# A change to a kernel

A Trainium2 kernel in Tile. Each change is traced through the code before it is run; then its result is given, and at the end why.

## The inputs

From the reference program:

~~~python
D_MODEL = 1024
BATCH = 1
SEQ = 512
DEPTH = 2
GRID_W = 64
NORM_EPS = 1e-6
NA_HEADS = 8
NA_HEAD_DIM = 64
NA_WIDTH = NA_HEADS * NA_HEAD_DIM
NA_KH_MAX = 8
NA_KW = 16
SSD_D_INNER = D_MODEL
SSD_HEAD_DIM = 64
SSD_HEADS = SSD_D_INNER // SSD_HEAD_DIM
SSD_GROUPS = 4
SSD_STATE = 128
SSD_CONV = 4
SSD_CHUNK = 128
SSD_CONV_DIM = SSD_D_INNER + 2 * SSD_GROUPS * SSD_STATE
DT_MIN = 0.001
DT_MAX = 0.1
EVEN_SPLITS = [NA_WIDTH, 2 * NA_WIDTH, 3 * NA_WIDTH,
               3 * NA_WIDTH + SSD_D_INNER,
               3 * NA_WIDTH + SSD_D_INNER + SSD_CONV_DIM]
EVEN_IN_WIDTH = 3 * NA_WIDTH + SSD_D_INNER + SSD_CONV_DIM + 2 * SSD_HEADS
EVEN_MIX_WIDTH = NA_WIDTH + SSD_D_INNER
GQA_HEADS = 16
GQA_KV_HEADS = 4
GQA_HEAD_DIM = 64
GQA_Q_WIDTH = GQA_HEADS * GQA_HEAD_DIM
GQA_KV_WIDTH = GQA_KV_HEADS * GQA_HEAD_DIM
ODD_IN_WIDTH = GQA_Q_WIDTH + 2 * GQA_KV_WIDTH
ROPE_THETA = 10000.0
Q_BLOCK = 128
FFN_HIDDEN = -(-8 * D_MODEL // (3 * 256)) * 256
N_ODD = DEPTH // 2
~~~

The reference program's inputs, by name, type and shape:

~~~text
x: float32 [1, 512, 1024]
even_mix_norm: float32 [1, 1024]
even_w_in: float32 [1, 1024, 4640]
na_q_norm: float32 [1, 64]
na_k_norm: float32 [1, 64]
na_rel_bias: float32 [1, 8, 15, 31]
ssd_conv_w: float32 [1, 4, 2048]
ssd_conv_b: float32 [1, 2048]
ssd_dt_bias: float32 [1, 2, 16]
ssd_A_log: float32 [1, 2, 16]
ssd_D: float32 [1, 16]
ssd_out_norm: float32 [1, 1024]
even_w_out: float32 [1, 1536, 1024]
odd_mix_norm: float32 [1, 1024]
odd_w_qkv: float32 [1, 1024, 1536]
gqa_q_norm: float32 [1, 64]
gqa_k_norm: float32 [1, 64]
odd_w_out: float32 [1, 1024, 1024]
ffn_norm: float32 [2, 1024]
ffn_w13: float32 [2, 1024, 5632]
ffn_w2: float32 [2, 2816, 1024]
~~~

## The kernel

This version passes the check below. Parts that the changes do not touch are left out, as marked.

~~~python
from contextlib import ExitStack
import numpy as np
import concourse.bass as bass
import concourse.tile as tile
from concourse import mybir
from concourse._compat import with_exitstack
F32 = mybir.dt.float32
F32R = mybir.dt.float32r
AF = mybir.ActivationFunctionType
ALU = mybir.AluOpType
AX = mybir.AxisListType
PSUM = bass.MemoryType.PSUM
DRAM = bass.MemoryType.DRAM
P = 128
S = 512
D = 1024
KB = D // P
EPS = 1e-6
GRID_W = 64
ROWS = S // GRID_W
NA_H = 8
NA_KW = 16
HD = 64
SSD_H = 16
SSD_G = 4
RG = SSD_H // SSD_G
NCH = 4
FFN_HIDDEN = 2816
HB = FFN_HIDDEN // P
GQ_H = 16
GQ_KV = 4
NEG = -1.0e30
NA_WIN = ((0, 1), (1, 2), (2, 3), (0, 3))
W2_SPLIT = (8, 8, 6)
NSLOT = 12
SCRATCH = 1024
SHIFT = 72
PB, HLB = 6, 4
WARM = 10
WR, WH, WL = 2, 3, 3
LNEXP = "natural_log_exp_and_others"
_VEC = [("g_even", 8), ("g_ffn0", 8), ("g_odd", 8), ("g_ffn1", 8), ("conv_w", 64), ("conv_b", 16),
        ("out_norm", 8), ("dskip", 8), ("na_q", 1), ("na_k", 1), ("gq_q", 2), ("gq_k", 2),
        ("a_log", 32), ("dt_b", 32)]
VOFF = {}
_o = 0
for _n, _w in _VEC:
    VOFF[_n] = _o
    _o += _w
NVEC = _o
_CST = [("ident", 128), ("ones", 128), ("le", 128), ("ge", 128), ("bo64", 128), ("bo32", 128), ("sel", 2)]
COFF = {}
_o = 0
for _n, _w in _CST:
    COFF[_n] = _o
    _o += _w
NCST = _o
@with_exitstack
def encoder_kernel(ctx: ExitStack, tc: tile.TileContext, xt, vec, cst, rope, nab, w_v, w_qk, w_dt, w_ssd,
                   w_o0, w_t0, w_fa, w_fb, w_kv, w_gv, w_gq, w_o1, out):
    nc = tc.nc
    V, A, G, T = nc.vector, nc.scalar, nc.gpsimd, nc.tensor
    kp = ctx.enter_context(tc.tile_pool(name="kp", bufs=1))
    xpool = ctx.enter_context(tc.tile_pool(name="xpool", bufs=KB))
    sp = ctx.enter_context(tc.tile_pool(name="sp", bufs=NSLOT))
    xgpool = ctx.enter_context(tc.tile_pool(name="xgpool", bufs=2 * KB))
    wsp = ctx.enter_context(tc.tile_pool(name="wsp", bufs=1))
    sm = ctx.enter_context(tc.tile_pool(name="sm", bufs=3))
    dp = ctx.enter_context(tc.tile_pool(name="dp", bufs=1, space=DRAM))
    pp = ctx.enter_context(tc.tile_pool(name="pp", bufs=1, space=PSUM))
    V.memset(sm.tile([P, SHIFT], F32, name="shift", tag="shift", bufs=1)[:, 0:1], 0.0)
    BANKS = {"p": 2, "x": 1, "s": 2, "t": 2, "c": 1}
    turns = {"p": ["p", "p", "x"]}
    def bank(name, tag="p"):
        if tag in turns:
            turns[tag].append(turns[tag].pop(0))
            tag = turns[tag][-1]
        return pp.tile([P, S], F32, name=name, tag=f"p{tag}", bufs=BANKS[tag])
    def slot(name, dt=F32):
        return sp.tile([P, S], dt, name=name, tag="s")
    def xslot(name, dt=F32):
        return xpool.tile([P, S], dt, name=name, tag="x")
    def xgslot(name):
        return xgpool.tile([P, S], F32R, name=name, tag="xg")
    def laner(pool):
        def lane(name, tag, bufs, dt=F32, cols=S):
            return pool.tile([P, cols], dt, name=name, tag=tag, bufs=bufs)
        return lane
    def small(name, cols, bufs=3, parts=P, dt=F32):
        return sm.tile([parts, cols], dt, name=name, tag=f"sm_{name}", bufs=bufs)
    def f(ap):
        return ap.bitcast(F32)
    cstt = kp.tile([P, NCST], F32, name="cstt")
    vect = kp.tile([P, NVEC], F32, name="vect")
    epst = kp.tile([P, 1], F32, name="epst")
    V.memset(epst, EPS)
    def cs(n, w=None):
        o = COFF[n]
        return cstt[:, o:o + (w or dict(_CST)[n])]
    def vc(n, i=0, w=1):
        o = VOFF[n] + i
        return vect[:, o:o + w]
    ident, ones = cs("ident"), cs("ones")
    ones_r = kp.tile([P, P], F32R, name="ones_r")
    def sum_rows(ps, sq, name, eng=V):
        hi, lo = slot(f"{name}_qh", F32R), slot(f"{name}_ql", F32R)
        A.activation(hi, sq, AF.Copy)
        eng.tensor_tensor(lo, sq, f(hi), ALU.subtract)
        T.matmul(ps, ones_r, lo, start=True, stop=False)
        T.matmul(ps, ones_r, hi, start=False, stop=True)
    def load_w(src, cols, name, eng=None):
        hi = wsp.tile([P, 1024], F32R, name=f"{name}_h", tag="wh", bufs=WH)
        lo = wsp.tile([P, 1024], F32R, name=f"{name}_l", tag="wl", bufs=WL)
        raw = wsp.tile([P, 1024], F32, name=f"{name}_r", tag="wr", bufs=WR)[:, 0:cols]
        nc.sync.dma_start(raw, src)
        A.activation(hi[:, 0:cols], raw, AF.Copy)
        (eng or V).tensor_tensor(lo[:, 0:cols], raw, f(hi)[:, 0:cols], ALU.subtract)
        return hi, lo
    def mm3(ps, w, wc, x, xc, first, last, wn=P):
        (wh, wl), (xh, xl) = w, x
        a, b = slice(wc, wc + wn), xc
        T.matmul(ps, wl[:, a], xh[:, b], start=first, stop=False)
        T.matmul(ps, wh[:, a], xl[:, b], start=False, stop=False)
        T.matmul(ps, wh[:, a], xh[:, b], start=False, stop=last)
    ALL = slice(0, S)
    def stream(blocks, ahead):
        ws = []
        for n, (_, matmuls) in enumerate(blocks):
            while len(ws) < min(len(blocks), n + 1 + ahead):
                ws.append(blocks[len(ws)][0]())
            yield from matmuls(ws[n])
    def project(ps, src, xg, name, eng=None):
        w = load_w(src, 1024, name, eng)
        for k in range(KB):
            mm3(ps, w, k * P, xg[k], ALL, k == 0, k == KB - 1)
    def prep(xt, g, name, mk=xgslot):
        hi, lo = mk(f"{name}_xh"), mk(f"{name}_xl")
        A.activation(hi, xt, AF.Copy, scale=g)
        V.scalar_tensor_tensor(lo, xt, g, f(hi), ALU.mult, ALU.subtract)
        return hi, lo
    def accsq(acc, xt, name, eng=V):
        if acc is None:
            acc = slot(f"{name}_acc")
            A.activation(acc, xt, AF.Square)
            return acc
        sq = slot(f"{name}_sq")
        A.activation(sq, xt, AF.Square)
        eng.tensor_tensor(acc, acc, sq, ALU.add)
        return acc
    def rsqrt_wide(ps, inv, name):
        m = slot(f"{name}_m")
        A.activation(m, ps, AF.Identity, scale=inv, bias=epst)
        return rsqrt_tile(m, name)
    def rsqrt_tile(m, name):
        r = slot(f"{name}_r")
        t = slot(f"{name}_t")
        A.activation(r, m, AF.Ln)
        A.activation(r, r, AF.Exp, scale=-0.5)
        A.activation(t, r, AF.Square)
        V.tensor_tensor(t, t, m, ALU.mult)
        V.tensor_scalar(t, t, -0.5, 1.5, ALU.mult, ALU.add)
        V.tensor_tensor(r, r, t, ALU.mult)
        return r
    def rsqrt_small(m, r, t):
        A.activation(r, m, AF.Ln)
        A.activation(r, r, AF.Exp, scale=-0.5)
        V.tensor_tensor(t, r, r, ALU.mult)
        V.tensor_tensor(t, t, m, ALU.mult)
        V.tensor_scalar(t, t, -0.5, 1.5, ALU.mult, ALU.add)
        V.tensor_tensor(r, r, t, ALU.mult)
    def bcast_rstd(acc, name):
        ps = bank(f"{name}_ss", "c")
        sum_rows(ps, acc, name)
        return rsqrt_wide(ps, 1.0 / D, name)
    res = [None] * KB
    def even_mixer(lp):
        lane = laner(lp)
        def mixslot(name):
            return lane(name, "mix", 20, F32R)
# ... lines 180 to 183 left out
        for _ in range(WARM):
# ... lines 185 to 188 left out
        for n in range(2):
            t = lp.tile([P, 6, S], F32R, name=f"early{n}", tag="grp", bufs=3)
            early += [t[:, i] for i in range(6)]
        early += [mixslot(f"early{n}") for n in range(12, 16)]
        for k in range(KB):
# ... lines 194 to 196 left out
            if kk == 0:
                vws.append(wsp.tile([P, 1024], F32, name=f"wv{c}_r", tag="wr", bufs=WR))
# ... lines 199 to 204 left out
        for k in range(KB):
            c, kk = k // 2, k % 2
            xe.append(prep(res[k], vc("g_even", k), f"e{k}", lambda name: early.pop(0)))
            if kk == 0:
                wh = wsp.tile([P, 1024], F32R, name=f"wv{c}_h", tag="wh", bufs=WH)
                wl = wsp.tile([P, 1024], F32R, name=f"wv{c}_l", tag="wl", bufs=WL)
# ... lines 211 to 248 left out
        def v3(t):
            return t.rearrange("p (a h) -> p a h", a=4)
        def pi(t):
            return t.rearrange("p (r g c) -> p g r c", r=8, g=8, c=8)
        def cols(t):
            return t.rearrange("p (g r c) -> p g r c", r=8, g=8, c=8)
        xn = []
        def normalise(k):
            t = slot(f"n{k}")
            V.tensor_tensor(pi(t), cols(res[k]), cols(rstd), ALU.mult)
            xn.append(prep(t, vc("g_even", k), f"n{k}"))
        HALF = slice(0, 64), slice(64, 128)
        def qk_matmuls(w, name):
            qk_bank.append(bank(name))
            for k in range(KB):
                mm3(qk_bank[-1], w, k * P, xe[k], ALL, k == 0, k == KB - 1)
                yield
# ... lines 266 to 310 left out
        qk, qk_bank = {}, []
        def qk_blocks(b):
            yield lambda: load_w(w_qk[b], 1024, f"wq{b}"), lambda w: q_block(w, b)
            yield lambda: load_w(w_qk[4 + b], 1024, f"wk{b}"), lambda w: k_block(w, b)
        ctx_n = [None] * 4
# ... lines 316 to 347 left out
        def na_transposes(h):
            sts, pts = na[h], []
            for j in range(2):
                pt = bank(f"npt{h}_{j}", "t")
                for a in range(4):
                    c0 = (a % 2) * 256 + j * P
                    T.transpose(pt[:, a * P:(a + 1) * P], sts[a // 2][:, c0:c0 + P], ident)
                t = lane(f"nps{h}_{j}", "n", 8)
                if j:
                    V.tensor_copy(t, pt)
                else:
                    A.activation(t, pt, AF.Copy)
                pts.append(t)
            na[h] = pts
# ... lines 362 to 376 left out
        W = NCH * 32
# ... lines 378 to 380 left out
        cumd = dp.tile([2, 16, S], F32, name="cumd")
        ecumd = dp.tile([2, 16, S], F32, name="ecumd")
        def d3v(t):
            return t.rearrange("p (c h) -> p c h", c=NCH)
        def dt_path():
            dps = bank("dps")
            raw = wsp.tile([P, 1024], F32, name="wdt_r", tag="wr", bufs=WR)[:, 0:S]
            wdt = wsp.tile([P, 1024], F32R, name="wdt_h", tag="wh", bufs=WH)[:, 0:KB * 96]
            raw = raw.rearrange("p (k n) -> p k n", k=KB)
            w3 = wdt.rearrange("p (k n) -> p k n", k=KB)
            nc.sync.dma_start(raw, w_dt.rearrange("p (k n) -> p k n", k=KB))
            A.activation(w3[:, :, 32:96], raw, AF.Copy)
            V.tensor_tensor(w3[:, :, 0:32], raw[:, :, 0:32], f(w3[:, :, 32:64]), ALU.subtract)
            for k in range(KB):
                T.matmul(dps[0:64], wdt[:, k * 96 + 32:k * 96 + 96], xn[k][1], start=k == 0, stop=False)
                T.matmul(dps[0:64], wdt[:, k * 96:k * 96 + 64], xn[k][0], start=False, stop=k == KB - 1)
            dr = slot("dtr")
            dtmp = slot("dtmp")
            A.activation(dtmp[0:32], dps[32:64], AF.Copy)
            V.tensor_tensor(dr[0:32], dps[0:32], dtmp[0:32], ALU.add)
            d1, d2, d3, d4 = (dtmp[:, i * W:(i + 1) * W] for i in range(4))
            aa = d1
# ... lines 403 to 405 left out
            V.tensor_tensor(d3v(d1), d3v(dtp[:, 0:W]), vc("dt_b", 0, 32).unsqueeze(1).to_broadcast([P, NCH, 32]),
                            ALU.add)
            V.tensor_scalar(d2, d1, -1.0, None, ALU.mult)
            V.tensor_tensor(d2, d1, d2, ALU.max)
            A.activation(d2, d2, AF.Exp, scale=-1.0)
            V.tensor_scalar(d3, d2, 2.0, None, ALU.add)
            V.reciprocal(d3, d3)
            V.tensor_tensor(d2, d2, d3, ALU.mult)
            V.tensor_tensor(d3, d2, d2, ALU.mult)
            V.tensor_scalar(d4, d3, 2.0 / 17.0, None, ALU.mult)
            for n in (15, 13, 11, 9, 7, 5, 3):
                V.scalar_tensor_tensor(d4, d4, 2.0 / n, d3, ALU.add, ALU.mult)
            V.scalar_tensor_tensor(d4, d4, 2.0, d2, ALU.add, ALU.mult)
            V.scalar_tensor_tensor(dt, d1, 0.0, d4, ALU.max, ALU.add)
            A.activation(ea, vc("a_log", 0, 32), AF.Exp)
            V.scalar_tensor_tensor(d3v(aa), d3v(dt), -1.0, ea.unsqueeze(1).to_broadcast([P, NCH, 32]),
                                   ALU.mult, ALU.mult)
            cps = bank("cps", "t")
            T.matmul(cps[:, 0:64], cs("le"), d3v(aa)[:, :, 0:16], start=True, stop=True)
            T.matmul(cps[:, 64:128], cs("ge"), d3v(aa)[:, :, 16:32], start=True, stop=True)
            T.matmul(cps[:, 128:256], ones, aa, start=True, stop=True)
            for d in range(2):
                V.tensor_copy(d3v(cum)[:, :, d * 16:(d + 1) * 16],
                              cps[:, d * 64:(d + 1) * 64].rearrange("p (c h) -> p c h", c=NCH))
            V.tensor_scalar(ncum, cum, -1.0, None, ALU.mult)
            V.tensor_tensor(wst, cps[:, 128:256], cum, ALU.subtract)
            A.activation(wst, wst, AF.Exp)
            V.tensor_tensor(wst, wst, dt, ALU.mult)
# ... lines 434 to 443 left out
            A.activation(er[0:32], ctp[0:32], AF.Exp)
            nc.sync.dma_start(cumd.rearrange("d h n -> (d h) n"), cr[0:32])
            nc.sync.dma_start(ecumd.rearrange("d h n -> (d h) n"), er[0:32])
        ssd_out = [None] * 8
        def conv(ps, cb, o):
            A.activation(o, ps, AF.Identity, scale=vc("conv_w", cb * 4 + 2), bias=vc("conv_b", cb))
            for j in (0, 1, 3):
                a, b = max(0, 2 - j), min(S, S + 2 - j)
                V.scalar_tensor_tensor(o[:, a:b], ps[:, a + j - 2:b + j - 2], vc("conv_w", cb * 4 + j), o[:, a:b],
                                       ALU.mult, ALU.add)
        def ssd_blocks(g):
            gt = lp.tile([P, 6, S], F32, name=f"grp{g}", tag="grp", bufs=3)
            conv_cols = (8 + g, 12 + g, 2 * g, 2 * g + 1)
            def matmuls(w, i):
                ps = bank(f"g{g}_{i}")
                for k in range(KB):
                    mm3(ps, w, k * P, xn[k], ALL, k == 0, k == KB - 1)
                    yield
                if i > 3:
                    A.activation(gt[:, i], ps, AF.Copy)
                else:
                    conv(ps, conv_cols[i], gt[:, i])
                if i == 3:
                    si = A.activation(gt, gt, AF.Silu)
                    with tc.issue_after(si.ins):
                        with tc.high_priority():
                            A.preload_act_table_set(LNEXP)
                    ready[g] = gt
            for i in (4, 5, 0, 1, 2, 3):
                yield (lambda i=i: load_w(w_ssd[g * 6 + i], 1024, f"w{g}_{i}", V if g == 0 else G)), lambda w, i=i: matmuls(w, i)
        ready = {}
        def c4(t):
            return t.rearrange("p (c l) -> p c l", c=NCH)
        def ssd_group(g, gt):
            bT, cT, xT, zs = gt[:, 0], gt[:, 1], (gt[:, 2], gt[:, 3]), (gt[:, 4], gt[:, 5])
            ps = bank(f"bt{g}", "t")
            for c in range(NCH):
                T.transpose(ps[:, c * P:(c + 1) * P], bT[:, c * P:(c + 1) * P], ident)
            btok = slot(f"btok{g}")
            A.activation(btok, ps, AF.Copy)
            xtok = []
            for i in range(2):
                ps = bank(f"xt{g}_{i}", "t")
                for c in range(NCH):
                    T.transpose(ps[:, c * P:(c + 1) * P], xT[i][:, c * P:(c + 1) * P], ident)
                t = slot(f"xtok{g}_{i}")
                A.activation(t, ps, AF.Copy)
                xtok.append(t)
            ps = bank(f"cb{g}", "t")
            for c in range(NCH):
                T.matmul(ps[:, c * P:(c + 1) * P], bT[:, c * P:(c + 1) * P], cT[:, c * P:(c + 1) * P],
                         start=True, stop=True)
            cbl, cbg = slot(f"cbl{g}"), slot(f"cbg{g}")
            for t, n in ((cbl, "le"), (cbg, "ge")):
                V.tensor_tensor(c4(t), c4(ps), cs(n).unsqueeze(1).to_broadcast([P, NCH, P]), ALU.mult)
            xw = []
            for d in range(2):
                for i in range(2):
                    t = xslot(f"xw{g}_{d}_{i}")
                    h0 = d * 16 + g * RG + 2 * i
                    (V if d == 0 else G).tensor_tensor(t.rearrange("p (c h e) -> p c h e", c=NCH, h=2),
                                    xtok[i].rearrange("p (c h e) -> p c h e", c=NCH, h=2),
                                    d3v(wst)[:, :, h0:h0 + 2].unsqueeze(3).to_broadcast([P, NCH, 2, HD]), ALU.mult)
                    xw.append(t)
            H = lane(f"H{g}", "hs", 1, cols=3 * S).rearrange("p (n d h e) -> p n d h e", n=3, d=2, h=RG)
            for n in range(3):
                sps = bank(f"st{g}_{n}", "s")
                for d in range(2):
                    c = (n, 3 - n)[d]
                    for i in range(2):
                        o = d * 256 + i * P
                        T.matmul(sps[:, o:o + P], btok[:, c * P:(c + 1) * P],
                                 xw[2 * d + i][:, c * P:(c + 1) * P], start=True, stop=True)
                s5 = sps.rearrange("p (d h e) -> p d h e", d=2, h=RG)
                if n == 0:
                    A.activation(H[:, 0], s5, AF.Copy)
                    continue
                V.tensor_tensor(H[:, n], H[:, n - 1],
                                dec[:, n - 1, :, g * RG:(g + 1) * RG].unsqueeze(3).to_broadcast([P, 2, RG, HD]),
                                ALU.mult)
                V.tensor_tensor(H[:, n], H[:, n], s5, ALU.add)
            ys = []
            for i in range(2):
                yd = bank(f"yd{g}_{i}", "c")
                es = []
                for hh in range(2):
                    h = g * RG + 2 * i + hh
                    m = lane(f"m{h}", "n", 8)
                    cf, cbk = lane(f"cf{h}", "n", 8), lane(f"cb{h}", "n", 8)
                    e = cf
                    nc.sync.dma_start(cf, cumd[0, h:h + 1, :].to_broadcast([P, S]))
                    nc.sync.dma_start(cbk, cumd[1, h:h + 1, :].to_broadcast([P, S]))
                    em, mm = hh == 1, i == 1
                    def per_chunk(t):
                        return t[:, :, 16 + h:17 + h].to_broadcast([P, NCH, P])
                    if mm:
                        mb = lane(f"mb{h}", "n", 8)
                        G.tensor_tensor(c4(mb), c4(cbg), per_chunk(d3v(dt)), ALU.mult)
                    if em:
                        G.tensor_tensor(c4(cbk), c4(cbk), per_chunk(d3v(cum)), ALU.subtract)
                    for c in range(NCH):
                        cc = slice(c * P, (c + 1) * P)
                        jf, jb = c * 32 + h, c * 32 + 16 + h
                        A.activation(m[:, cc], cbl[:, cc], AF.Copy, scale=dt[:, jf:jf + 1])
                        if not mm:
                            V.scalar_tensor_tensor(m[:, cc], cbg[:, cc], dt[:, jb:jb + 1], m[:, cc],
                                                   ALU.mult, ALU.add)
                        A.activation(e[:, cc], cf[:, cc], AF.Identity, bias=ncum[:, jf:jf + 1])
                        if not em:
                            V.scalar_tensor_tensor(e[:, cc], cbk[:, cc], cum[:, jb:jb + 1], e[:, cc],
                                                   ALU.subtract, ALU.min)
                    if mm:
                        V.tensor_tensor(m, m, mb, ALU.add)
                    if em:
                        V.tensor_tensor(e, e, cbk, ALU.min)
                    A.activation(e, e, AF.Exp)
                    V.tensor_tensor(e, e, m, ALU.mult)
                    es.append(e)
                for c in range(NCH):
                    for hh, e in enumerate(es):
                        T.matmul(yd[64 * hh:64 * hh + 64, c * P:(c + 1) * P],
                                 xtok[i][:, c * P + hh * 64:c * P + hh * 64 + 64], e[:, c * P:(c + 1) * P],
                                 start=True, stop=True)
                y = slot(f"y{g}_{i}")
                V.scalar_tensor_tensor(yd, xT[i], vc("dskip", 2 * g + i), yd, ALU.mult, ALU.add)
                for d in range(2):
                    yo = bank(f"yo{g}_{i}_{d}", "t")
                    ec = lane(f"ec{g}_{i}_{d}", "nb", 2)
                    for hh in range(2):
                        h = g * RG + 2 * i + hh
                        nc.sync.dma_start(ec[64 * hh:64 * hh + 64, :], ecumd[d, h:h + 1, :].to_broadcast([64, S]))
                    for n in range(3):
                        c = n + 1 if d == 0 else 2 - n
                        T.matmul(yo[:, c * P:(c + 1) * P], H[:, n, d, 2 * i:2 * i + 2], cT[:, c * P:(c + 1) * P],
                                 start=True, stop=True)
                    rng = slice(P, S) if d == 0 else slice(0, 3 * P)
                    V.tensor_tensor(ec[:, rng], yo[:, rng], ec[:, rng], ALU.mult)
                    V.tensor_tensor(yd[:, rng], yd[:, rng], ec[:, rng], ALU.add)
                V.tensor_tensor(y, yd, zs[i], ALU.mult)
                ys.append(y)
            gs = bank(f"gs{g}", "s")
            sqs = [slot(f"gsq{g}_{i}") for i in range(2)]
            for i in range(2):
                A.activation(sqs[i], ys[i], AF.Square)
            V.tensor_tensor(sqs[0], sqs[0], sqs[1], ALU.add)
            sum_rows(gs, sqs[0], f"gs{g}")
            r = rsqrt_wide(gs, 1.0 / 256, f"gn{g}")
            for i in range(2):
                yn = slot(f"yn{g}_{i}")
                V.tensor_tensor(cols(yn), pi(ys[i]), pi(r), ALU.mult)
                ssd_out[2 * g + i] = prep(yn, vc("out_norm", 2 * g + i), f"so{g}_{i}",
                                          mixslot if g < 3 else xgslot)
        blocks = [t for b in range(4) for t in qk_blocks(b)] + list(ssd_blocks(0))
        fill = stream(blocks, 1)
        quota = (12, 12, 10, 10, 8, 8, 6, 6, 6, 6)
        steps = [0]
        def run(n):
            for _ in range(n):
                next(fill, None)
                steps[0] += 1
                if steps[0] == 96:
                    dt_path()
        run(32)
        for i in range(10):
            n = quota[i]
            cuts = (0, (n + 2) // 3, (2 * n + 2) // 3, n)
            if i < 8:
                while steps[0] < 16 * (i // 2 + 1) + 1:
                    run(1)
                na_scores(i)
            run(cuts[1])
            if i >= 2:
                na_values(i - 2)
            run(cuts[2] - cuts[1])
            if 1 <= i < 9:
                na_transposes(i - 1)
            run(cuts[3] - cuts[2])
        for g in range(SSD_G):
            if g:
                fill = stream(list(ssd_blocks(g)), 1)
            for _ in fill:
                pass
            ssd_group(g, ready[g])
        mix = ctx_n + ssd_out
        for k in range(KB):
            res[k] = xslot(f"xr{k}")
            nc.sync.dma_start(res[k], xt[k])
        for o in range(KB):
            ps = bank(f"oA{o}")
            for k, n in ((0, 5), (5, 5)):
                w = load_w(w_o0[o, :, k * P:(k + n) * P], n * P, f"wo{o}_{k}", G)
                for kk in range(n):
                    mm3(ps, w, kk * P, mix[k + kk], ALL, k + kk == 0, k + kk == 9)
            V.tensor_tensor(res[o], res[o], ps, ALU.add)
        tail(w_t0, mix[10:], "t0")
    def tail(src, blocks, name):
        ws = [load_w(src[i], 1024, f"w{name}_{i}") for i in range(2)]
        for o in range(KB):
            ps = bank(f"{name}_{o}")
            for k in range(2):
                mm3(ps, ws[o // 4], (o % 4 * 2 + k) * P, blocks[k], ALL, k == 0, k == 1)
            V.tensor_tensor(res[o], res[o], ps, ALU.add)
    def prep_all(gname, name):
        return [prep(res[k], vc(gname, k), f"{name}{k}") for k in range(KB)]
    def sumsq(name, eng=G):
        acc = None
        for k in range(KB):
            acc = accsq(acc, res[k], name, eng)
        return acc
    def ffn(layer, gname, hp):
        hlane = laner(hp)
        turns["f"] = ["p", "s", "t", "x", "s", "t", "p"]
        def fbank(name):
            return bank(name, "f")
        xg = prep_all(gname, f"f{layer}")
        hb = []
        rstd = None
        for i in range(HB):
            gp, up = fbank(f"fg{layer}_{i}"), fbank(f"fu{layer}_{i}")
            project(gp, w_fa[layer, 2 * i], xg, f"wfg{layer}_{i}")
            project(up, w_fa[layer, 2 * i + 1], xg, f"wfu{layer}_{i}")
            if i == 0:
                rstd = bcast_rstd(sumsq(f"f{layer}", V), f"fr{layer}")
            g, s = slot(f"g{layer}_{i}"), slot(f"s{layer}_{i}")
            V.tensor_tensor(g, gp, rstd, ALU.mult)
            A.activation(s, g, AF.Silu)
            V.tensor_tensor(g, up, rstd, ALU.mult)
            V.tensor_tensor(g, g, s, ALU.mult)
            hi, lo = hlane(f"hh{layer}_{i}", "h", 2 * HB, F32R), hlane(f"hl{layer}_{i}", "h", 2 * HB, F32R)
            A.activation(hi, g, AF.Copy)
            V.tensor_tensor(lo, g, f(hi), ALU.subtract)
            hb.append((hi, lo))
        for o in range(KB):
            ps = fbank(f"fo{layer}_{o}")
            k0 = 0
            for j, n in enumerate(W2_SPLIT):
                w = load_w(w_fb[layer, o, :, k0 * P:(k0 + n) * P], n * P, f"wf2{layer}_{o}_{j}")
                for k in range(n):
                    mm3(ps, w, k * P, hb[k0 + k], ALL, k0 + k == 0, k0 + k == HB - 1)
                k0 += n
            V.tensor_tensor(res[o], res[o], ps, ALU.add)
            if layer == 1:
                nc.sync.dma_start(out[o], res[o])
    def odd_mixer(op):
        lane = laner(op)
# ... lines 689 to 693 left out
        def rope_tabs(gn, name, scale=1.0):
            tabs = []
            for tab, gi in ((cost, 0), (sint, 1), (sint, 0), (cost, 1)):
                t = slot(f"{name}_tab")
                V.tensor_scalar(t, tab, vc(gn, gi), scale, ALU.mult, ALU.mult)
                tabs.append(t)
            return tabs
        def rotate(pa, pb, tabs, name):
            outs = []
            for n, (ta, tb, op) in enumerate(((tabs[0], tabs[1], ALU.subtract), (tabs[2], tabs[3], ALU.add))):
                a, b = slot(f"{name}_ra{n}"), slot(f"{name}_rb{n}")
                V.tensor_tensor(a, pa, ta, ALU.mult)
                V.tensor_tensor(b, pb, tb, ALU.mult)
                V.tensor_tensor(a, a, b, op)
                outs.append(a)
            return outs
        def sslot(name):
            return slot(name, F32R)
        def split(t, name, mk=sslot, eng=V):
            hi, lo = mk(f"{name}_sh"), mk(f"{name}_sl")
            A.activation(hi, t, AF.Copy)
            eng.tensor_tensor(lo, t, f(hi), ALU.subtract)
            return hi, lo
        def stack(dst, parts, r):
            for n, src in enumerate(parts):
                nc.sync.dma_start(f(dst)[32 * n:32 * n + 32], f(src)[32 * r:32 * r + 32])
        ktab = rope_tabs("gq_k", "kt")
        pa, pb = bank("kpa"), bank("kpb")
# ... lines 722 to 725 left out
        for n, ps in enumerate((pa, pb)):
            A.activation(ksq[n], ps, AF.Square)
        V.tensor_tensor(ksq[0], ksq[0], ksq[1], ALU.add)
        ra, rb = rotate(pa, pb, ktab, "k")
        pst = bank("orst", "c")
        for t in range(4):
            T.matmul(pst[:, t:t + 1], acc[:, t * P:(t + 1) * P], ones[:, 0:1], start=True, stop=True)
        rt, rtm, rtt = small("ort", 4, 1), small("ortm", 4, 1), small("ortt", 4, 1)
        V.tensor_scalar(rtm, pst[:, 0:4], 1.0 / D, EPS, ALU.mult, ALU.add)
        rsqrt_small(rtm, rt, rtt)
        ss = bank("oss", "c")
        T.matmul(ss, ones, acc, start=True, stop=True)
        em = slot("oem")
        V.tensor_scalar(em, ss, EPS / D, EPS * EPS, ALU.mult, ALU.add)
        def head_rstd(sq, name):
            ps = bank(f"{name}_ss", "s")
            T.matmul(ps, cs("bo32"), sq, start=True, stop=True)
            m = slot(f"{name}_m")
            V.scalar_tensor_tensor(m, ps, 1.0 / HD, em, ALU.mult, ALU.add)
            return rsqrt_tile(m, name)
        r = head_rstd(ksq[0], "ok")
# ... lines 747 to 749 left out
        for t, src in ((ka, ra), (kb_, rb)):
            A.activation(t[:, 0], src, AF.Copy)
            V.tensor_tensor(t[:, 1], src, f(t[:, 0]), ALU.subtract)
        KHL = []
        def stack_k(j):
            t = lane(f"K{j}", "kv", GQ_KV, F32R, 2 * S).rearrange("p (s n) -> p s n", s=2)
            stack(t, (ka, kb_, ka, kb_), j)
            KHL.append(t)
# ... lines 758 to 760 left out
        def ctxslot(name):
            return lane(name, "ctx", 12, F32R)
        later = []
        def after(steps, fn):
            later.append([steps, fn])
        def step(flush=False):
            for item in list(later):
                item[0] -= 1
                if flush or item[0] <= 0:
                    later.remove(item)
                    item[1]()
        def q_blocks(g, eng):
            banks = []
            def matmuls(w):
                banks.append(bank(f"q{g}_{len(banks)}"))
                for k in range(KB):
                    mm3(banks[-1], w, k * P, xg[k], ALL, k == 0, k == KB - 1)
                    yield
                sq = slot(f"oqsq{g}_{len(banks)}")
                A.activation(sq, banks[-1], AF.Square)
                sqs.append(sq)
                if len(sqs) == 2:
                    V.tensor_tensor(sqs[0], sqs[0], sqs[1], ALU.add)
                    after(4, lambda: q_finish(g, banks, sqs[0]))
# ... lines 785 to 787 left out
        def q_finish(g, banks, sq):
# ... lines 789 to 794 left out
            QS = []
# ... lines 796 to 801 left out
        def scores(i):
            h, u = divmod(i, 2)
            g, j = divmod(h, 4)
            QS = qs_of[g]
            pr = []
            for t in (2 * u, 2 * u + 1):
                sps = bank(f"os{h}_{t}", "s")
                T.matmul(sps, QS[j][:, t * P:(t + 1) * P], KHL[g][:, 1], start=True, stop=False)
                T.matmul(sps, QS[j][:, t * P:(t + 1) * P], KHL[g][:, 0], start=False, stop=True)
                mx, sums = small("omx", 1, 6), small("osum", 1, 6)
                V.tensor_reduce(mx, sps, AX.X, ALU.max, negate=True)
                p_ = lane(f"op{h}_{t}", "p", PB)
                A.activation(p_, sps, AF.Exp, bias=mx, accum_out=sums)
# ... lines 815 to 818 left out
        def transposes(i, kp):
            pr = probs[i]
            pt = bank(f"opt{i}_{kp}", "t")
            for a in range(2):
                for n in range(2):
                    T.transpose(pt[:, a * 256 + n * P:a * 256 + (n + 1) * P],
                                pr[n][:, (2 * kp + a) * P:(2 * kp + a + 1) * P], ident)
            hl = lane(f"opt{i}_{kp}", "pt", HLB, F32R, 2 * S)
            A.activation(hl[:, 0:S], pt, AF.Copy)
            V.tensor_tensor(hl[:, S:2 * S], pt, f(hl[:, 0:S]), ALU.subtract)
            trans[i, kp] = hl
        def values(i, kp):
# ... lines 831 to 834 left out
            cp = pair["cp"]
            hl = trans.pop((i, kp))
            cols = slice(u * 256, u * 256 + 256)
            for a in range(2):
                lv = vhl[2 * kp + a][:, g * P:(g + 1) * P]
                T.matmul(cp[:, cols], lv, hl[:, S + a * 256:S + (a + 1) * 256], start=kp + a == 0, stop=False)
                T.matmul(cp[:, cols], lv, hl[:, a * 256:(a + 1) * 256], start=False, stop=kp + a == 2)
            if kp + u < 2:
                return
# ... lines 844 to 846 left out
            tmp = lane(f"oct{h}", "cx", 2)
            A.activation(tmp[0:64], cp[64:128], AF.Copy)
            V.tensor_tensor(cx[64 * (j % 2):64 * (j % 2) + 64], cp[0:64], tmp[0:64], ALU.add)
            if j % 2 == 1:
                ctxb[h // 2] = split(cx, f"cx{h}", xgslot if h >= 12 else ctxslot, V if h >= 14 else G)
        def out_blocks(part):
            def matmuls(w, half):
                while ctxb[2 * part + 1] is None:
                    yield
                for o in range(4 * half, 4 * half + 4):
                    ps = bank(f"o1{part}_{o}")
                    for k in range(2):
                        mm3(ps, w, (o % 4 * 2 + k) * P, ctxb[2 * part + k], ALL, k == 0, k == 1)
                        yield
                    V.tensor_tensor(res[o], res[o], ps, ALU.add)
            for half in range(2):
                yield (lambda half=half: load_w(w_o1[part, half], 1024, f"wo{part}_{half}", G)), \
                    (lambda w, half=half: matmuls(w, half))
        def run(gen, n=None):
            for _ in (gen if n is None else range(n)):
                if n is not None:
                    next(gen, None)
                step()
        run(stream(list(q_blocks(0, V)), 1))
        wv = []
        for c in range(4):
            hi, lo = ctxslot(f"wgvh{c}"), ctxslot(f"wgvl{c}")
            if c % 2 == 0:
                raw = wsp.tile([P, 1024], F32, name=f"wgv{c}_r", tag="wr", bufs=WR)
                nc.sync.dma_start(raw, w_gv[c // 2])
            part = raw[:, c % 2 * S:(c % 2 + 1) * S]
            A.activation(hi, part, AF.Copy)
            G.tensor_tensor(lo, part, f(hi), ALU.subtract)
            wv.append((hi, lo))
        vhl = []
        for t in range(4):
            ps = bank(f"gv{t}", "s")
            for k in range(KB):
                (wh, wl), (xh, xl) = wv[k // 2], xg[k]
                ts_ = slice(t * P, (t + 1) * P)
                ws_ = slice((k % 2) * 256, (k % 2) * 256 + 256)
                T.matmul(ps[:, 0:256], xh[:, ts_], wl[:, ws_], start=k == 0, stop=False)
                T.matmul(ps[:, 0:256], xl[:, ts_], wh[:, ws_], start=False, stop=False)
                T.matmul(ps[:, 0:256], xh[:, ts_], wh[:, ws_], start=False, stop=k == KB - 1)
            vv = slot(f"gvv{t}")
            A.activation(vv[:, 0:256], ps[:, 0:256], AF.Copy, scale=rt[:, t:t + 1])
            v = lane(f"gvt{t}", "vt", 4, F32R)
            vh = v.rearrange("p (h s e) -> p h s e", h=GQ_KV, s=2)
            v4 = vv[:, 0:256].rearrange("p (h e) -> p h e", h=GQ_KV)
            A.activation(vh[:, :, 0], v4, AF.Copy)
            V.tensor_tensor(vh[:, :, 1], v4, f(vh[:, :, 0]), ALU.subtract)
            vhl.append(v)
            step(True)
        blocks = (list(q_blocks(1, G)) + list(q_blocks(2, G)) + list(q_blocks(3, G))
                  + [b for part in range(3) for b in out_blocks(part)])
        fill = stream(blocks, 2)
        run(fill, 8)
        step(True)
        for j in range(1, GQ_KV):
            stack_k(j)
        quota = (5, 5, 4) + 13 * (2,) + (3, 2, 2, 2, 2, 3, 2, 2, 2, 2, 3, 2, 2, 3, 2, 2, 3, 3, 3)
        lag_t, lag_v = 2, 3
        for i in range(32 + lag_v):
            n = quota[i]
            cuts = (0, (n + 2) // 3, (2 * n + 2) // 3, n)
            if i < 32:
                scores(i)
            run(fill, cuts[1])
            for kp in range(2):
                if 0 <= i - lag_v < 32:
                    values(i - lag_v, kp)
                if 0 <= i - lag_t < 32:
                    transposes(i - lag_t, kp)
                run(fill, cuts[kp + 2] - cuts[kp + 1])
            step()
        run(fill)
        tail(w_o1[3], ctxb[6:], "t1")
    with tc.tile_pool(name="lp", bufs=1, reuse_waits="tile") as lp:
        even_mixer(lp)
    with tc.tile_pool(name="hp0", bufs=1, reuse_waits="tile") as hp:
        ffn(0, "g_ffn0", hp)
    with tc.tile_pool(name="op", bufs=1, reuse_waits="tile") as op:
        odd_mixer(op)
    with tc.tile_pool(name="hp1", bufs=1, reuse_waits="tile") as hp:
        ffn(1, "g_ffn1", hp)
_INS = ["xt", "vec", "cst", "rope", "nab", "w_v", "w_qk", "w_dt", "w_ssd", "w_o0", "w_t0", "w_fa", "w_fb",
        "w_kv", "w_gv", "w_gq", "w_o1"]
def _tiles(w, cols=P):
    k, n = w.shape
    return np.ascontiguousarray(w.reshape(k // P, P, n // cols, cols).transpose(2, 1, 0, 3)).reshape(
        n // cols, P, (k // P) * cols)
def _out_tiles(w):
    k = w.shape[0] - 2 * P
    t = w[k:].reshape(2, P, 2, 4, P).transpose(2, 1, 3, 0, 4).reshape(2, P, 1024)
    return _tiles(w[:k]), t
def _consts():
    i = np.arange(P)
    ident = np.eye(P)
    le = i[:, None] <= i[None, :]
    ge = i[:, None] >= i[None, :]
    bo64 = (i[:, None] // 64) == (i[None, :] // 64)
    bo32 = (i[:, None] // 32) == (i[None, :] // 32)
    sel2 = (i[:, None] // 64) == np.arange(2)[None, :]
    return np.concatenate([ident, np.ones((P, P)), le, ge, bo64, bo32, sel2], 1).astype(np.float32)
def _order():
    r8 = np.arange(8)
    return (r8[None, :, None] * GRID_W + r8[:, None, None] * 8 + r8[None, None, :]).reshape(-1)
def _rope():
    t = _order()
    row = (t // GRID_W).astype(np.float32)
    col = (t % GRID_W).astype(np.float32)
    ad = HD // 2
    fr = np.power(np.float32(10000.0), -(np.arange(0, ad, 2, dtype=np.float32) / np.float32(ad))).astype(np.float32)
    ang = np.concatenate([row[:, None] * fr, col[:, None] * fr], -1).astype(np.float32)
    return np.stack([np.tile(np.cos(ang).T, (4, 1)), np.tile(np.sin(ang).T, (4, 1))]).astype(np.float32)
def _layout(x):
    a = {}
    a["xt"] = np.ascontiguousarray(x["x"][0][_order()].T).reshape(KB, P, S)
    v = {}
    col = lambda t: t.reshape(-1, P).T
# ... lines 967 to 974 left out
    v["na_q"] = np.tile(x["na_q_norm"][0], 2)[:, None]
    v["na_k"] = np.tile(x["na_k_norm"][0], 2)[:, None]
    v["gq_q"] = np.tile(x["gqa_q_norm"][0].reshape(32, 2), (4, 1))
    v["gq_k"] = np.tile(x["gqa_k_norm"][0].reshape(32, 2), (4, 1))
    v["a_log"] = np.tile(x["ssd_A_log"][0].reshape(1, 32), (P, 1))
    v["dt_b"] = np.tile(x["ssd_dt_bias"][0].reshape(1, 32), (P, 1))
    a["vec"] = np.concatenate([v[n] for n, _ in _VEC], 1)
    a["cst"] = _consts()
    a["rope"] = _rope()
    order = (7, 0, 1, 2, 3, 4, 5, 6)
    r8 = np.arange(8)
    nab = np.full((NA_H, P, 4, 256), NEG, np.float32)
    for qa in range(4):
        qg = np.array([2 * qa, 2 * qa + 1])
        rq = np.broadcast_to(r8[None, :, None], (2, 8, 8)).reshape(-1)
        cq = np.broadcast_to(qg[:, None, None] * 8 + r8[None, None, :], (2, 8, 8)).reshape(-1)
        kg = np.array([order[2 * t + n] for t in NA_WIN[qa] for n in range(2)])
        rk = np.broadcast_to(r8[None, :, None], (4, 8, 8)).reshape(-1)
        ck = np.broadcast_to(kg[:, None, None] * 8 + r8[None, None, :], (4, 8, 8)).reshape(-1)
# ... lines 994 to 1004 left out
    zt, xt_ = _tiles(w[:, 1536:2560]), _tiles(w[:, 2560:4608])
    a["w_ssd"] = np.stack([t for g in range(SSD_G) for t in
                           (xt_[8 + g], xt_[12 + g], xt_[2 * g], xt_[2 * g + 1], zt[2 * g], zt[2 * g + 1])])
    wo = x["even_w_out"][0]
    a["w_o0"], a["w_t0"] = _out_tiles(wo)
    fa = []
    for i in range(2):
# ... lines 1012 to 1016 left out
    def pairs(t):
        n = t.shape[1] // 256
        return np.ascontiguousarray(t.reshape(D, n, 4, 32, 2).transpose(0, 1, 4, 2, 3)).reshape(D, n * 256)
# ... lines 1020 to 1024 left out
def kernel(**inputs):
    import concourse.bacc as _bacc
    import concourse.tile as _tile
    from concourse.bass_utils import run_bass_kernel_spmd as _run
    nc = _bacc.Bacc("TRN2", target_bir_lowering=False, num_devices=1, dynamic_dma_scratch_size=SCRATCH)
    lay = _layout({k: np.asarray(v) for k, v in inputs.items()})
    arrays, args = {}, []
    for name in _INS:
        a = lay[name]
        arrays[f"in_{name}"] = a
        args.append(nc.dram_tensor(f"in_{name}", a.shape, F32, kind="ExternalInput").ap())
    args.append(nc.dram_tensor("out_0", (KB, P, S), F32, kind="ExternalOutput").ap())
    with _tile.TileContext(nc) as tc:
        encoder_kernel(tc, *args)
    r = _run(nc, [arrays], core_ids=[0])
# ... lines 1040 to 1042 left out
~~~

## The check

Each version is built for the chip and then run in the instruction-level simulator with its race detector on. The run must end, and the outputs must be finite and agree with the reference within bounds. A version can fail by a data race, a semaphore race, a deadlock, NaN or inf, wrong values, a read of memory that it has not written, or a refusal by the build. The simulator fills memory that was never written with NaN and refuses most reads of bytes that still belong to an earlier tile. Tile gives a tile its slot at its first write; tiles of one tag take their slots in the order in which the code first writes them, while other ready work may be reordered; a deadlock over slots is found when the kernel is built. The race detector takes semaphore waits and drains, with what follows from them, as order. Queue order serves between TensorE's matmuls and transposes, except in the row-tile case below; on another engine it does not order a compute instruction's write after an earlier compute instruction's read, whatever the distance. It also counts as data races, when nothing orders them, two engines on one PSUM bank and 32-partition quadrant, reads included; two matmuls from different row tiles of one tiling mode into one bank and quadrant; and two Pool instructions in which different Q7 cores both read or both write the same 16 partitions, the cores being counted from each operand's start partition. A wait on an engine's compute instruction covers its earlier compute instructions. Most reads of SBUF or PSUM bytes last written under another tensor's name are refused, padding included.

## Change 1, to the kernel above

~~~diff
--- before.py
+++ after.py
@@ -33,8 +33,13 @@
 NA_WIN = ((0, 1), (1, 2), (2, 3), (0, 3))
 W2_SPLIT = (8, 8, 6)
 NSLOT = 12
-SCRATCH = 1024
-SHIFT = 72
+NA_QUOTA = (12, 12, 10, 10, 8, 8, 6, 6, 6, 6)
+DT_STEP = 96
+LEAD = (12, 12, 12, 0)
+SSD_QUOTA = ((10, 8, 10, 2, 12), (10, 8, 10, 2, 12), (10, 8, 10, 2, 12), (10, 8, 10, 2, 12))
+NORM_LAG = (12, 12, 6, 14)
+SCRATCH = 2048
+SHIFT = 136
 PB, HLB = 6, 4
 WARM = 10
 WR, WH, WL = 2, 3, 3
@@ -505,6 +510,7 @@
                                     xtok[i].rearrange("p (c h e) -> p c h e", c=NCH, h=2),
                                     d3v(wst)[:, :, h0:h0 + 2].unsqueeze(3).to_broadcast([P, NCH, 2, HD]), ALU.mult)
                     xw.append(t)
+            yield 0
             H = lane(f"H{g}", "hs", 1, cols=3 * S).rearrange("p (n d h e) -> p n d h e", n=3, d=2, h=RG)
             for n in range(3):
                 sps = bank(f"st{g}_{n}", "s")
@@ -522,6 +528,7 @@
                                 dec[:, n - 1, :, g * RG:(g + 1) * RG].unsqueeze(3).to_broadcast([P, 2, RG, HD]),
                                 ALU.mult)
                 V.tensor_tensor(H[:, n], H[:, n], s5, ALU.add)
+            yield 1
             ys = []
             for i in range(2):
                 yd = bank(f"yd{g}_{i}", "c")
@@ -559,6 +566,7 @@
                     A.activation(e, e, AF.Exp)
                     V.tensor_tensor(e, e, m, ALU.mult)
                     es.append(e)
+                yield 2 + 2 * i
                 for c in range(NCH):
                     for hh, e in enumerate(es):
                         T.matmul(yd[64 * hh:64 * hh + 64, c * P:(c + 1) * P],
@@ -581,31 +589,62 @@
                     V.tensor_tensor(yd[:, rng], yd[:, rng], ec[:, rng], ALU.add)
                 V.tensor_tensor(y, yd, zs[i], ALU.mult)
                 ys.append(y)
-            gs = bank(f"gs{g}", "s")
+                if i == 0:
+                    yield 3
+            ssd_y[g] = ys
+        ssd_y = {}
+        def ssd_norm(g):
+            ys = ssd_y[g]
             sqs = [slot(f"gsq{g}_{i}") for i in range(2)]
             for i in range(2):
                 A.activation(sqs[i], ys[i], AF.Square)
             V.tensor_tensor(sqs[0], sqs[0], sqs[1], ALU.add)
-            sum_rows(gs, sqs[0], f"gs{g}")
+            hi, lo = slot(f"gs{g}_qh", F32R), slot(f"gs{g}_ql", F32R)
+            A.activation(hi, sqs[0], AF.Copy)
+            V.tensor_tensor(lo, sqs[0], f(hi), ALU.subtract)
+            yield
+            gs = bank(f"gs{g}", "s")
+            T.matmul(gs, ones_r, lo, start=True, stop=False)
+            T.matmul(gs, ones_r, hi, start=False, stop=True)
             r = rsqrt_wide(gs, 1.0 / 256, f"gn{g}")
             for i in range(2):
                 yn = slot(f"yn{g}_{i}")
                 V.tensor_tensor(cols(yn), pi(ys[i]), pi(r), ALU.mult)
                 ssd_out[2 * g + i] = prep(yn, vc("out_norm", 2 * g + i), f"so{g}_{i}",
                                           mixslot if g < 3 else xgslot)
-        blocks = [t for b in range(4) for t in qk_blocks(b)] + list(ssd_blocks(0))
-        fill = stream(blocks, 1)
-        quota = (12, 12, 10, 10, 8, 8, 6, 6, 6, 6)
-        steps = [0]
+        def out_blocks():
+            for k in range(KB):
+                res[k] = xslot(f"xr{k}")
+                nc.sync.dma_start(res[k], xt[k])
+            ps = {}
+            order = [(o, 0) for o in range(3)] + [(o, 8) for o in range(3)] + [(o, k) for o in range(3, KB) for k in (0, 8)]
+            for o, k in order:
+                n = 2 if k else 8
+                if not k:
+                    ps[o] = bank(f"oA{o}")
+                w = load_w(w_o0[o, :, k * P:(k + n) * P], n * P, f"wo{o}_{k}", G)
+                for kk in range(n):
+                    mm3(ps[o], w, kk * P, (ctx_n + ssd_out)[k + kk], ALL, k + kk == 0, k + kk == 9)
+                    yield
+                if k:
+                    V.tensor_tensor(res[o], res[o], ps[o], ALU.add)
+        blocks = [t for b in range(4) for t in qk_blocks(b)] + [t for g in range(SSD_G) for t in ssd_blocks(g)]
+        def both():
+            yield from stream(blocks, 1)
+            yield from out_blocks()
+        fill = both()
+        steps, later = [0], []
         def run(n):
             for _ in range(n):
                 next(fill, None)
                 steps[0] += 1
-                if steps[0] == 96:
+                if steps[0] == DT_STEP:
                     dt_path()
+                if later and steps[0] >= later[0][0]:
+                    next(later.pop(0)[1], None)
         run(32)
         for i in range(10):
-            n = quota[i]
+            n = NA_QUOTA[i]
             cuts = (0, (n + 2) // 3, (2 * n + 2) // 3, n)
             if i < 8:
                 while steps[0] < 16 * (i // 2 + 1) + 1:
@@ -619,22 +658,18 @@
                 na_transposes(i - 1)
             run(cuts[3] - cuts[2])
         for g in range(SSD_G):
-            if g:
-                fill = stream(list(ssd_blocks(g)), 1)
-            for _ in fill:
-                pass
-            ssd_group(g, ready[g])
+            while steps[0] < 64 + 48 * (g + 1) + LEAD[g]:
+                run(1)
+            for at in ssd_group(g, ready[g]):
+                run(SSD_QUOTA[g][at])
+            norm = ssd_norm(g)
+            next(norm)
+            later.append((steps[0] + NORM_LAG[g], norm))
+        while later:
+            run(1)
+        for _ in fill:
+            pass
         mix = ctx_n + ssd_out
-        for k in range(KB):
-            res[k] = xslot(f"xr{k}")
-            nc.sync.dma_start(res[k], xt[k])
-        for o in range(KB):
-            ps = bank(f"oA{o}")
-            for k, n in ((0, 5), (5, 5)):
-                w = load_w(w_o0[o, :, k * P:(k + n) * P], n * P, f"wo{o}_{k}", G)
-                for kk in range(n):
-                    mm3(ps, w, kk * P, mix[k + kk], ALL, k + kk == 0, k + kk == 9)
-            V.tensor_tensor(res[o], res[o], ps, ALU.add)
         tail(w_t0, mix[10:], "t0")
     def tail(src, blocks, name):
         ws = [load_w(src[i], 1024, f"w{name}_{i}") for i in range(2)]
@@ -922,7 +957,8 @@
         run(fill)
         tail(w_o1[3], ctxb[6:], "t1")
     with tc.tile_pool(name="lp", bufs=1, reuse_waits="tile") as lp:
-        even_mixer(lp)
+        with tc.manual_schedule(engines={mybir.EngineType.PE}):
+            even_mixer(lp)
     with tc.tile_pool(name="hp0", bufs=1, reuse_waits="tile") as hp:
         ffn(0, "g_ffn0", hp)
     with tc.tile_pool(name="op", bufs=1, reuse_waits="tile") as op:
~~~

### Trace

1. The hunks, in order.
   - Constants: `NA_QUOTA`, `DT_STEP`, `LEAD`, `SSD_QUOTA` and `NORM_LAG` are added. `SCRATCH` goes from 1024 to 2048 and `SHIFT` from 72 to 136 columns.
   - `ssd_group` becomes a generator that yields 0, 1, 2, 3, 4. Other PE work (banks `pp`/`px`, tags `wr`, `wh`, `wl`) is issued at each yield.
   - The norm moves into `ssd_norm` (tag `s`, bank `ps`), with one yield in front of the bank.
   - `out_blocks` in the even mixer takes eight `x` slots for `xr0..7`, then banks `oA0..7`, in 8+2 blocks.
   - `both()` chains all 32 projection blocks and then `out_blocks`. `run` also fires delayed norms.
   - The group loop runs by step counts, and the old `res` reload and `oA` loop are removed.
   - `even_mixer` is wrapped in `manual_schedule` for PE.

2. Constants and space. `SHIFT` adds 64 columns of fp32, which is 256 bytes per partition, and `SCRATCH` adds 1024. Growth is small and the pool total cannot be formed, because lanes are left out. Only `shift[:, 0:1]` is written and no printed line reads the tile.

3. Step arithmetic in the NA part. `NA_QUOTA` sums to 84, and `run(32)` comes first. Before i=2 the count is 56 against 33. Before i=4 it is 76 against 49, and before i=6 it is 92 against 65. The inner `while` adds nothing, so the NA part ends at 116. `dt_path()` runs at step 96, inside it. The bodies of `q_block` and `k_block` are left out. The printed guard `16 * (i // 2 + 1) + 1`, together with `qk_matmuls` yielding 8 times, gives 16 steps per pair, so 64 for the qk blocks.

4. When does `ready[g]` exist? Each `matmuls(w, i)` yields after each of 8 k, and its evacuation runs on the following `next`. Group g has six blocks, so 48 yields. `ready[g] = gt` is therefore set at step 64 + 48(g+1) + 1, which gives 113, 161, 209 and 257.
   - Group 0 starts at 112 + 12 = 124, and 113 is behind it.
   - The quotas 10+8+10+2+12 = 42 end group 0 at 166.
   - Group 1 starts at 172 and ends at 214.
   - Group 2 starts at 220 and ends at 262.
   - Group 3 needs 256 + 0, and the count is already 262.

   Could `ready[3]` raise a KeyError because LEAD is 0? The 12-step run at yield 4 of group 2 carries the count past 257, so the key exists.

5. The same arithmetic fixes where `out_blocks` begins. There are 256 yields in `stream(blocks, 1)`. Call 257 evacuates the last block, exhausts the stream and falls through to `yield from out_blocks()`. In group 2 the count after yield 0 is 230, after yield 1 it is 238, after yield 2 it is 248, after yield 3 it is 250, and yield 4 runs 251 to 262. Call 257 is thus made inside group 2, before `ssd_group(3, ...)` has started.

6. What call 257 writes: `for k in range(KB): res[k] = xslot(f"xr{k}")` and `nc.sync.dma_start(res[k], xt[k])`. These are eight tiles of tag `x`, all first written here in code order. The pool is `tc.tile_pool(name="xpool", bufs=KB)`, which has 8 slots. Earlier holders include the initial residual tiles, last needed for normalisation, and `xw0..xw2`. The last reader of `xw2` is the `st2_n` matmul, in code between yields 0 and 1 of group 2, so it precedes call 257. Eight slots can therefore come free and `xr0..xr7` fill all of them.

7. What asks for tag `x` next? `ssd_group(3, ready[3])` runs `t = xslot(f"xw{g}_{d}_{i}")` four times before its first yield, from step 262. Each is first written by a V or G `tensor_tensor`. In code order these are tiles 9 to 12 behind the eight `xr`, so `xw3_0_0` needs some `xr` to be released.

8. Can any `xr` be released first? `res[o]` is updated in place in `out_blocks` and updated again by `tail(w_t0, mix[10:], "t0")`. It is then read by `prep_all` and `sumsq` in `ffn(0, ...)`, and kept on through the odd mixer to `dma_start(out[o], res[o])`. No later `xslot` takes it over in printed code, so every `xr` lives to the end of the kernel. `mix[10:]` is `ssd_out[6:8]`, which is group 3. That group's `y` goes through `H`, built from the `st3_n` matmuls that read `xw3`. So `xw3` waits for `xr`, `xr` waits for `tail` and later readers, and `tail` waits for `xw3`. That is a cycle.

9. Could the scheduler avoid it by writing `xw3` earlier than `xr`? First writes within one tag follow code order, so the vector work cannot overtake the DMAs. The old code placed the `xr` loop after the whole group loop, so all `xw` tiles were dead by then. The cycle does not depend on timing.

10. The other moved reads. In `out_blocks`, k 0..7 use `ctx_n` and `ssd_out[0..3]`. Group 1's norm fires at 214 + 12 = 226, before 257. The k=8 entries start after 24 steps, at 281, and need `ssd_out[4..5]`; group 2's norm fires at 262 + 6 = 268. No `None` is reached. `oA0..oA2` hold the three `p`/`x` banks together, and `oA3` comes after `oA0` is evacuated, so the PSUM order closes.

11. The in-order PE schedule. The `oA0` matmuls at step 257 sit behind group 2's `yd` work and read tiles produced earlier in code. They do not need `xr` until the vector add. This adds no cycle of its own, and removes none.

12. Weighing. The PSUM and `ssd_out` suspicions close. The `x` tag does not: eight lifelong `xr` tiles come before four `xw3` tiles in an 8-slot pool, on every schedule. The forecast is that the build will find a slot deadlock at `xw3_0_0`. A space refusal is only a remote alternative.

Verdict before the run: it deadlocks (chance of passing: 4 in 100).

### Result

The version deadlocked.

~~~text
DeadlockException: Deadlock detected!
Tile ec3_1_0_3424 (needed by I-3425, InstDMACopy from kernel.py::582) is waiting for a slot of tag 'nb' of pool 'lp' (bufs=2); all of that tag's slots are held by ec3_0_0_3296, ec3_0_1_3305.
Tile xw3_0_0_3060 (needed by I-3061, InstTensorTensor from kernel.py::509) is waiting for a slot of tag 'x' of pool 'xpool' (bufs=8); all of that tag's slots are held by xr0_2951, xr1_2953, xr2_2955, xr3_2957, xr4_2959, xr5_2961, xr6_2963, xr7_2965.
Tile wo2_8_h_3253 (needed by I-3257, InstActivation from kernel.py::121) is waiting for a slot of tag 'wh' of pool 'wsp' (bufs=3); all of that tag's slots are held by wo0_8_h_3227, wo1_8_h_3240, wo2_0_h_3152.
Tile wo3_8_r_3371 (needed by I-3372, InstDMACopy from kernel.py::120) is waiting for a slot of tag 'wr' of pool 'wsp' (bufs=2); all of that tag's slots are held by wo2_8_r_3255, wo3_0_r_3269.
If the tiles on a line above must be live at the same time, raise bufs= for their tag or give some of them another tag.
  line 1073, in kernel: with _tile.TileContext(nc) as tc:
~~~

## Trying a fix

Steps 6 to 8 already found this. The message's `xw3_0_0` waits for tag `x` (bufs=8), all held by `xr0` to `xr7`, which `out_blocks` takes at call 257. A repair must place those first writes after the `xw3` tiles; the k=8 visits do.

~~~diff
--- before.py
+++ after.py
@@ -614,7 +614,4 @@
                                           mixslot if g < 3 else xgslot)
         def out_blocks():
-            for k in range(KB):
-                res[k] = xslot(f"xr{k}")
-                nc.sync.dma_start(res[k], xt[k])
             ps = {}
             order = [(o, 0) for o in range(3)] + [(o, 8) for o in range(3)] + [(o, k) for o in range(3, KB) for k in (0, 8)]
@@ -623,4 +620,7 @@
                 if not k:
                     ps[o] = bank(f"oA{o}")
+                else:
+                    res[o] = xslot(f"xr{o}")
+                    nc.sync.dma_start(res[o], xt[o])
                 w = load_w(w_o0[o, :, k * P:(k + n) * P], n * P, f"wo{o}_{k}", G)
                 for kk in range(n):
~~~

The `xw3` tiles are taken at step 262 and last read by the `st3_n` matmuls before call 281, where `xr0` is now taken. Every `xr` therefore finds a dead slot, and each add still follows its reload. The `nb`, `wh` and `wr` waits should clear once PE passes those matmuls. No space is added. The remaining risk is a race or a slot cycle in group 3 that the deadlock hid; passing is likely. Chance of passing: 85 in 100.

The patched version passed the check.

The run confirms that the patch cures the fault: the slot cycle is gone, the `nb`, `wh` and `wr` waits cleared with it, and group 3 hid no second fault. The patched version was not run on a chip. It gives up only the early issue of all eight reloads at call 257, keeping the interleaving. The try's "A repair must place those first writes after the `xw3` tiles" is too strict. The message also offers more `bufs` or another tag, where space allows, and holding back four of the eight reloads would already leave the four `xw3` tiles their slots. The counts of calls take 64 qk steps from the trace; the definitions of `q_block` and `k_block` are left out.

## Why change 1 failed

The rule that decides the case comes from the check's text: tiles of one tag are first written in the order in which the code writes them. The code's `bufs=KB` supplies the limit. Before the change the reload stood behind the whole group loop, so every `xw` tile already had its readers in the code ahead of it, and the long-lived tiles could come last.

On a chip. The build stops while the instructions are being ordered, so no program exists and nothing reaches a chip.

The trace in hindsight. Steps 5 to 9 decided it, and the counts, with those of steps 3 and 4, hold if the qk blocks take 64 steps: 116 after the NA part, 256 yields, entry at call 257, group 3 at 262, eight `xr` before four `xw3`. Step 11 is false in "sit behind group 2's `yd` work": the `run` at yield 4 comes before the second `yd` matmuls, so the `oA0` matmuls of calls 257 to 264 are issued partly ahead of them (257 to 262) and behind only those of i = 0. The verdict does not rest on it. The 64 steps, from step 3, and with them the 256 yields and call 257, rest on left-out block bodies; that the eight `xr` tiles took the slots before `xw3_0_0`, the message shows. The patched version keeps step 10's banks and `ssd_out` timing and passes, which settles those doubts and the space doubt of step 2 in the build and the simulator.

To carry over. When work is moved forward into an interleaved generator, count at which call its long-lived tiles are first written. Compare this with every later first write of the same tag: tiles whose last use waits on the others' work must leave those others as many slots as they need at one time.
